# A change to a kernel

A Trainium2 kernel in raw Bass. Each change is traced through the code before it is run; then its result is given, and at the end why.

## The inputs

From the reference program:

~~~python
D_MODEL = 1024
BATCH = 1
SEQ = 256
DEPTH = 2
HEAD_DIM = 64
BLOCK = 128
SB_HEADS = 4
SB_WIDTH = SB_HEADS * HEAD_DIM
RW_HEADS = 4
RW_WIDTH = RW_HEADS * HEAD_DIM
DECAY_LORA = 64
AAA_LORA = 64
GATE_LORA = 160
RW_GN_EPS = 64e-5
SW_HEADS = 8
SW_KV_HEADS = 2
SW_WIDTH = SW_HEADS * HEAD_DIM
SW_KV_WIDTH = SW_KV_HEADS * HEAD_DIM
WINDOW = 128
MIX_WIDTH = SB_WIDTH + RW_WIDTH + SW_WIDTH
RW_IN_SIZES = (RW_WIDTH, RW_WIDTH, RW_WIDTH, DECAY_LORA, AAA_LORA, GATE_LORA)
RW_IN_WIDTH = 3 * RW_WIDTH + DECAY_LORA + AAA_LORA + GATE_LORA
IN_SIZES = (SB_WIDTH, SB_WIDTH, SB_WIDTH, RW_IN_WIDTH, SW_WIDTH, SW_KV_WIDTH, SW_KV_WIDTH)
IN_WIDTH = 3 * SB_WIDTH + RW_IN_WIDTH + SW_WIDTH + 2 * SW_KV_WIDTH
D_FF = 2816
NORM_EPS = 1e-6
kernel_name = "hybrid_sb_rwkv7_swa_macaron"
_drawn_inputs = setup_inputs
def setup_inputs(seed: int = 0) -> dict:
    key = jax.random.key(seed)
    ks = iter(jax.random.split(key, 32))
    nrm = lambda shape, s: jax.random.normal(next(ks), shape, jnp.float32) * s
    L, D = DEPTH, D_MODEL
    gain = lambda shape: 1.0 + nrm(shape, 0.05)
    return {
        "x": jax.random.normal(next(ks), (BATCH, SEQ, D), jnp.float32),
        "ffn1_norm": gain((L, D)),
        "ffn1_w_in": nrm((L, D, 2 * D_FF), D ** -0.5),
        "ffn1_w_out": nrm((L, D_FF, D), D_FF ** -0.5),
        "mix_norm": gain((L, D)),
        "mix_w_in": nrm((L, D, IN_WIDTH), D ** -0.5),
        "mix_w_out": nrm((L, MIX_WIDTH, D), MIX_WIDTH ** -0.5),
        "rw_mu": jax.random.uniform(next(ks), (L, RW_IN_WIDTH), jnp.float32),
        "rw_w0": nrm((L, RW_WIDTH), 0.5),
        "rw_w_up": nrm((L, DECAY_LORA, RW_WIDTH), 0.5 * DECAY_LORA ** -0.5),
        "rw_a0": nrm((L, RW_WIDTH), 0.5),
        "rw_a_up": nrm((L, AAA_LORA, RW_WIDTH), 0.5 * AAA_LORA ** -0.5),
        "rw_g_up": nrm((L, GATE_LORA, RW_WIDTH), GATE_LORA ** -0.5),
        "rw_k_k": 0.85 + nrm((L, RW_WIDTH), 0.05),
        "rw_k_a": 1.0 + nrm((L, RW_WIDTH), 0.05),
        "rw_r_k": nrm((L, RW_HEADS, HEAD_DIM), 0.1),
        "rw_gn_g": gain((L, RW_WIDTH)),
        "rw_gn_b": nrm((L, RW_WIDTH), 0.02),
        "sw_sinks": nrm((L, SW_HEADS), 0.5),
        "ffn2_norm": gain((L, D)),
        "ffn2_w_in": nrm((L, D, 2 * D_FF), D ** -0.5),
        "ffn2_w_out": nrm((L, D_FF, D), D_FF ** -0.5),
        "final_norm": gain((D,)),
    }
def setup_inputs(seed=0):
    import zlib
    import numpy as np
    out = dict(_drawn_inputs(seed))
    spreads = {}
    factors = {'rw_k_k': 8.0, 'rw_k_a': 2.7, 'rw_gn_g': 2.948, 'rw_gn_b': 8.0, 'sw_sinks': 2.701}
    for name, (base, spread) in spreads.items():
        noise = np.random.default_rng([zlib.crc32(name.encode()), seed]).standard_normal(out[name].shape)
        drawn = base * np.exp(spread * noise) if base else spread * noise
        out[name] = __import__('jax').numpy.asarray(drawn.astype(out[name].dtype))
    for name, factor in factors.items():
        out[name] = (out[name] * factor).astype(out[name].dtype)
    return out
~~~

## The kernel

This version passes the check below. Parts that the changes do not touch are left out, as marked.

~~~python
from contextlib import ExitStack
import concourse.bass as bass
from concourse import mybir
ALU = mybir.AluOpType
ACT = mybir.ActivationFunctionType
AX_X = mybir.AxisListType.X
F32 = mybir.dt.float32
F32R = mybir.dt.float32r
BF16 = mybir.dt.bfloat16
P = 128
BANK = 512
NORM_EPS = 1e-6
GN_EPS = 64e-5
WINDOW = 128
HD = 64
# ... lines 16 to 20 left out
):
    _, T, D = x.shape
    DEPTH, F, _ = ffn1_w_out.shape
    TT = T // P
    KT = D // P
    GW = 2 * P
    NG = F // GW
    C = rw_w0.shape[1]
    CT = C // P
    NH = C // HD
    SB = NH * HD
    LORA = rw_w_up.shape[1]
    GATE = rw_g_up.shape[1]
    GH = GATE // 2
# ... lines 35 to 37 left out
    SCALE = HD ** -0.5
    E05 = 0.6065306597126334
    assert T == 2 * P and F % GW == 0 and CT == 2 and NH == 4 and LORA == 64
    RW0 = 3 * SB
    SW0 = RW0 + 3 * C + 2 * LORA + GATE
    IN_COLS = [
        (RW0 + 3 * C, 2 * LORA + GATE),
# ... lines 45 to 51 stand in the diff
    NIN = len(IN_COLS)
# ... lines 53 to 61 stand in the diff
        def sb(name, shape, dt=F32):
            return ctx.enter_context(nc.sbuf_tensor(name, shape, dt))
        class Signal:
            def __init__(self, name, per_layer, before=0, step=1):
                self.sem = ctx.enter_context(nc.semaphore(name))
# ... lines 67 to 79 left out
        x_sb = sb("x_sb", [P, TT, D])
        xs = sb("xs", [P, TT, D])
        gain = sb("gain", [P, D])
        ssq = sb("ssq", [P, TT])
        meansq = sb("meansq", [P, TT])
        rstd = sb("rstd", [P, TT])
# ... lines 86 to 88 left out
        act_hi = sb("act_hi", [P, KT, T], F32R)
        act_lo = sb("act_lo", [P, KT, T], F32R)
        raw = [sb(f"raw{s}", [P, PIECE[s]]) for s in range(SLOTS)]
        w_hi = [sb(f"w_hi{s}", [P, PIECE[s]], F32R) for s in range(SLOTS)]
        w_lo = [sb(f"w_lo{s}", [P, PIECE[s]], F32R) for s in range(SLOTS)]
        silu = sb("silu", [P, 2 * T])
# ... lines 95 to 100 stand in the diff
        head_ones = sb("head_ones", [P, P])
        head_of = sb("head_of", [P, 2])
        before = sb("before", [P, 3 * P], BF16)
# ... lines 104 to 110 left out
        p_mug = sb("p_mug", [GH, 2])
# ... lines 112 to 115 left out
        g_up = sb("g_up", [GH, 2, C])
# ... lines 117 to 144 left out
        vx = sb("vx", [P, CT, T])
# ... lines 146 to 173 left out
        y_sq = view(hid, 0, TT, C)
        sbq = sb("sbq", [P, CT, T])
        sbk = view(vx[:].rearrange("p c t -> p (c t)"), 0, CT, T)
        sbv = view(low, 4 * T, TT, SB)
        xs_flat = xs[:].rearrange("p t d -> p (t d)")
# ... lines 179 to 186 left out
        sw_neg = sb("sw_neg", [P, 2, SWH])
        sw_es = sb("sw_es", [P, 2, SWH])
# ... lines 189 to 195 stand in the diff
        slots_free = ctx.enter_context(nc.semaphore("slots_free"))
        x_loaded = ctx.enter_context(nc.semaphore("x_loaded"))
        stored = ctx.enter_context(nc.semaphore("stored"))
        loaded = [Signal(f"loaded{s}", USES[s], step=16) for s in range(SLOTS)]
        hi_ready = [Signal(f"hi_ready{s}", USES[s]) for s in range(SLOTS)]
        split_ready = [Signal(f"split_ready{s}", USES[s], before=1) for s in range(SLOTS)]
        used = [Signal(f"used{s}", USES[s], before=1) for s in range(SLOTS)]
# ... lines 203 to 206 left out
        x_ready = Signal("x_ready", NORMS * TT, before=TT)
        ssq_ready = Signal("ssq_ready", NORMS * TT)
        rstd_ready = Signal("rstd_ready", NORMS * TT)
        xs_ready = Signal("xs_ready", NORMS * TT, before=1)
        xt_ready = Signal("xt_ready", NORMS * 4)
        act_hi_ready = Signal("act_hi_ready", NORMS * 4)
        act_ready = Signal("act_ready", NORMS * 4)
        silu_ready = Signal("silu_ready", 2 * NG)
        hid_ready = Signal("hid_ready", 2 * NG)
        hid_hi_ready = Signal("hid_hi_ready", 2 * NG)
        hid_split = Signal("hid_split", 2 * NG)
        y_ready = Signal("y_ready", NORMS)
# ... lines 219 to 221 left out
        proj_out = Signal("proj_out", NIN)
        gate_out = Signal("gate_out", 1)
        zeroed = Signal("zeroed", 6)
        shifted = Signal("shifted", 5)
# ... lines 226 to 284 left out
        pair_split = Signal("pair_split", TILE_PAIRS)
        rwt_out = Signal("rwt_out", TT)
# ... lines 287 to 295 stand in the diff
            return t[:].rearrange("p a b -> p (a b)")
        block = ctx.enter_context(nc.Block())
        @block.sync
        def _(sp):
            def gain_load(layer, norm, w):
                sp.wait_ge(slots_free, 1)
                sp.wait_ge(*xs_ready(layer, norm * TT))
                sp.dma_start(gain[:], w.to_broadcast([P, D])).then_inc(gain_loaded.sem, 16)
# ... lines 304 to 311 stand in the diff
                col = slot * F + i * GW
                load(layer, slot, ffn_use(ffn, slot, i), block3(raw[slot], KT, GW),
# ... lines 314 to 320 stand in the diff
                load_in(layer, ffn, w_in, 0, 1)
                load_in(layer, ffn, w_in, 1, 1)
                load_down(layer, ffn, w_out, 0)
                with sp.Fori(1, NG - 1) as i:
# ... lines 325 to 327 left out
                load_down(layer, ffn, w_out, NG - 1)
            def param_loads(layer):
                def par(dst, src):
                    sp.dma_start(dst, src).then_inc(params.sem, 16)
                rkv = slice(0, 3 * C)
                wa = slice(3 * C, 3 * C + 2 * LORA)
# ... lines 334 to 348 left out
            def mixer_loads(layer):
                w_in = mix_w_in.rearrange("l (k p) c -> l p k c", p=P)
                w_out = mix_w_out.rearrange("l (k p) c -> l p k c", p=P)
                for m in range(NMIX):
                    slot, use = mix_use(m)
                    if m < NIN:
                        c0, n = IN_COLS[m]
                        load(layer, slot, use, block3(raw[slot], KT, n), w_in[layer, :, :, c0:c0 + n])
                    else:
                        kt = OUT_KT[m - NIN]
                        load(layer, slot, use, block3(raw[slot], 2, D), w_out[layer, :, kt:kt + 2, :])
            with sp.Fori(0, DEPTH) as layer:
# ... lines 361 to 363 left out
                param_loads(layer)
                mixer_loads(layer)
# ... lines 366 to 374 stand in the diff
            def const(instruction):
                n_const[0] += 1
# ... lines 377 to 380 left out
            def rstd_of(layer, norm, chained_at=None):
                for t in range(TT):
                    pool.wait_ge(*ssq_ready(layer, norm * TT + t + 1))
                    ms = meansq[:, t:t + 1]
                    pool_chain.link(pool, layer if chained_at is None else chained_at,
                                    pool.tensor_tensor(ms, ssq[:, t:t + 1], eps[:, 0:1], ALU.add))
                    pool.tensor_tensor(rstd[:, t:t + 1], ms, minus_half[:, 0:1], ALU.pow) \
                        .then_inc(rstd_ready.sem, 1)
# ... lines 389 to 413 left out
            for i, n in enumerate(LEVELS):
                first = level_mask[:, i, :].rearrange("p (b r u) -> p b r u", r=2, u=n)[:, :, 0, :]
# ... lines 416 to 428 left out
            pool.memset(gn_eps[:], GN_EPS).then_inc(consts_ready, 1)
            pool.wait_ge(consts_ready, 1)
            def mixer(layer):
# ... lines 432 to 453 left out
                pool.tensor_tensor(
# ... lines 455 to 457 left out
                    ALU.mult).then_inc(bonus_v_ready.sem, 1)
                for q in range(TT):
                    pool.wait_ge(*y_var(layer, q + 1))
                    pool_chain.link(pool, layer, pool.tensor_tensor(
                        y_rstd[:, q, :], y_rstd[:, q, :], gn_eps[:, 0:NH], ALU.add))
                    pool.tensor_tensor(y_rstd[:, q, :], y_rstd[:, q, :], minus_half[:, 0:NH], ALU.pow) \
                        .then_inc(y_rstd_ready.sem, 1)
            with pool.Fori(0, DEPTH) as layer:
# ... lines 466 to 471 left out
        def _(act):
            def hi(layer, slot, use, n):
                act.wait_ge(*loaded[slot](layer, use + 1))
                act.wait_ge(*used[slot](layer, use))
# ... lines 476 to 494 stand in the diff
                    n = ffn * NG + i
                    act.wait_ge(*used[0](layer, ffn_use(ffn, 0, i) + 1))
# ... lines 497 to 517 stand in the diff
            def mixer(layer):
                def project_out(m, dst, src, scale=1.0):
                    piece_out(layer, m)
                    act.activation(dst, src, ACT.Copy, scale=scale).then_inc(proj_out.sem, 1)
                    if m + SLOTS < NMIX:
                        mix_hi(layer, m + SLOTS)
                def two(b):
                    return bank[b][:].rearrange("p (c t) -> p c t", c=2)
                piece_out(layer, 0)
                act.copy(gate_p[:, :, 1:], bank[2][0:GH, :].rearrange("p (c t) -> p c t", c=2)) \
                    .then_inc(gate_out.sem, 1)
                project_out(0, lora_p[:, 1:], bank[0][:, 0:T])
                project_out(1, k_p[:, :, 1:], two(1))
# ... lines 531 to 533 left out
                act.activation(sig_g[:], xg[:], ACT.Tanh, scale=0.5).then_inc(sig_ready.sem, 1)
                project_out(2, r_p[:, :, 1:], two(0))
                act.wait_ge(*params_pool(layer, 2))
                for n, s in ((0, sig_w), (1, sig_a)):
                    act.wait_ge(*lora_out(layer, n + 1))
                    for c in range(CT):
                        ins = act.activation(s[:, c, :], bank[3 + n][:, c * T:(c + 1) * T], ACT.Tanh,
                                             bias=p_half[:, n, c:c + 1], scale=0.5)
                    ins.then_inc(sig_ready.sem, 1)
# ... lines 543 to 554 stand in the diff
                act.wait_ge(*g_out(layer, 1))
                act.copy(g_tok[:], two(2)).then_inc(g_ready.sem, 1)
                project_out(7, swq[:, 0:2, :], two(1), SCALE)
                project_out(8, swq[:, 2:4, :], two(0), SCALE)
                piece_out(layer, 9)
                act_chain.link(act, layer, act.copy(swk[:, 0, :], bank[1][:, 0:T]))
                for half in range(2):
                    act.dma_start(swk[half * HD:(half + 1) * HD, 1, :],
                                  swk[(1 - half) * HD:(2 - half) * HD, 0, :]).then_inc(swk_swapped.sem, 16)
                project_out(9, swv[:], bank[1][:, T:].rearrange("p (c t) -> p c t", c=TT))
                act.wait_ge(*bk_out(layer, 1))
                act.copy(bk_tok[:], two(3)).then_inc(bk_ready.sem, 1)
# ... lines 567 to 582 left out
                def tiles_hi(pair, k0, n_out, signal):
                    act.wait_ge(*signal(layer, n_out))
                    act.copy(act_hi[:, k0:k0 + 2, :], two(0)).then_inc(pair_hi.sem, 1)
# ... lines 586 to 593 left out
                def sw_turn(h):
# ... lines 595 to 598 left out
                    act.copy(sw_pt[:, i, :], bank[6 + i][:, 0:3 * P]).then_inc(swt_ready.sem, 1)
                for slot in range(NSLOT):
                    for what, h in SLOT[slot]:
                        if what == "sbz":
                            sb_log(h)
                        elif what == "sbi":
                            sb_exp(h)
                        elif what == "sbout":
                            tiles_hi(0, 0, NH, sbo_out)
                        elif what == "swmax":
                            sw_sink()
                        elif what == "swe":
                            sw_exp(h)
                        elif what == "swt":
                            sw_turn(h)
# ... lines 614 to 619 stand in the diff
                sa_out_(0)
                sa_out_(1)
                for q in range(TT):
                    act.wait_ge(*rwt_out(layer, q + 1))
                    act.copy(act_hi[:, 2:4, q * P:(q + 1) * P],
                             bank[6 + q][:, 0:2 * P].rearrange("p (c t) -> p c t", c=CT)) \
                        .then_inc(rwt_hi.sem, 1)
# ... lines 627 to 641 stand in the diff
            def lo(layer, slot, use, n):
                dve.wait_ge(*hi_ready[slot](layer, use + 1))
                dve.tensor_tensor(w_lo[slot][:, 0:n], raw[slot][:, 0:n],
                                  w_hi[slot][:, 0:n].bitcast(F32), ALU.subtract) \
# ... lines 646 to 678 stand in the diff
                    dve.wait_ge(*silu_ready(layer, n + 1))
                    dve.wait_ge(*used[1](layer, ffn_use(ffn, 1, i) + 1))
                    if not isinstance(i, int) or i > 0:
                        dve.wait_ge(*hid_split(layer, n))
# ... lines 683 to 712 stand in the diff
                def shift(n, dst, src, mu):
                    dve.wait_ge(*shifted(layer, n))
                    for c, m in enumerate(mu):
                        at = (slice(None), c) if len(mu) > 1 else (slice(None),)
                        cur = src[:, c, 1:] if len(mu) > 1 else src[:, 1:]
                        ins = dve.scalar_tensor_tensor(dst[at], dst[at], m, cur, ALU.mult, ALU.add)
# ... lines 719 to 730 left out
                dve.tensor_tensor(kk_sq[:], kkr[:], kkr[:], ALU.mult).then_inc(kk_sq_ready.sem, 1)
# ... lines 732 to 773 left out
                dve.tensor_tensor(km[:], chunks(kd), neg[:], ALU.mult).then_inc(chan_ready.sem, 1)
# ... lines 775 to 797 left out
                for q in range(TT):
# ... lines 799 to 801 left out
                    dve.tensor_tensor(inv_t[:, mat4(q), :], over4(ident[:]), inv_t[:, mat4(q), :],
                                      ALU.subtract).then_inc(inv_ready.sem, 1)
# ... lines 804 to 821 left out
                def sw_bias(h):
                    slope = 2.0 ** (-8.0 * (h + 1) / SWH)
                    dve.wait_ge(*swz_out(layer, h + 1))
                    dve.scalar_tensor_tensor(sw_p[:, h, :], dist[:], -slope, bank[6 + h % NZ][:, 0:3 * P],
                                             ALU.mult, ALU.add).then_inc(swz_ready.sem, 1)
# ... lines 827 to 831 left out
                def sw_maxima():
# ... lines 833 to 836 left out
                    dve.tensor_tensor(sw_es[:], sinks[:].unsqueeze(1).to_broadcast([P, 2, SWH]), sw_max[:],
                                      ALU.subtract).then_inc(sw_max_ready.sem, 1)
                def sw_norm(half):
                    hs = slice(4 * half, 4 * half + 4)
                    dve.wait_ge(*swe_ready(layer, 4 * half + 4))
# ... lines 842 to 849 left out
                for slot in range(NSLOT):
                    lev, phase = slot // 2 + 1, slot % 2
                    for q in range(TT):
# ... lines 853 to 860 left out
                        else:
# ... lines 862 to 865 left out
                            dve.tensor_tensor(inv_t[:, mat4(q), :], inv_t[:, mat4(q), :],
                                              four(bank[2 + q]), ALU.subtract).then_inc(inv_ready.sem, 1)
# ... lines 868 to 900 left out
                def gate_heads(q):
# ... lines 902 to 904 left out
                    link(dve.tensor_tensor(y_c[:, q, :], y_c[:, q, :], gn[:, 1, :], ALU.add))
                    dve.wait_ge(*bonus_v_ready(layer, 1))
                    link(dve.tensor_tensor(y_c[:, q, :], y_c[:, q, :], bonus_v[:, q, :], ALU.add))
                    dve.wait_ge(*g_ready(layer, 1))
                    dve.tensor_tensor(y_c[:, q, :], y_c[:, q, :], g_tok[:, q, :], ALU.mult) \
# ... lines 910 to 913 left out
                for h in range(NH):
                    c, ch = h // 2, slice(HD * (h % 2), HD * (h % 2) + HD)
                    ins = dve.tensor_scalar(s0[ch, c, h % 2, :],
                                            bank[1][ch, BANK - C + c * HD:BANK - C + (c + 1) * HD],
                                            hop_decay[ch, c:c + 1], None, ALU.mult)
                ins.then_inc(s0_ready.sem, 1)
                group_norm(0)
# ... lines 921 to 926 stand in the diff
                    dve.wait_ge(*rwt_hi(layer, q + 1))
                    dst = (slice(None), slice(2, 4), slice(q * P, (q + 1) * P))
                    dve.tensor_tensor(act_lo[dst], bank[6 + q][:, 0:2 * P].rearrange("p (c t) -> p c t", c=CT),
                                      act_hi[dst].bitcast(F32), ALU.subtract).then_inc(rwt_split.sem, 1)
            for s in range(SLOTS):
                dve.engine_nop().then_inc(split_ready[s].sem, 1)
                dve.engine_nop().then_inc(used[s].sem, 1)
            dve.engine_nop().then_inc(xs_ready.sem, 1)
            dve.engine_nop().then_inc(slots_free, 1)
# ... lines 936 to 949 stand in the diff
                    .then_inc(params_pool.sem, 1)
# ... lines 951 to 961 stand in the diff
                w, a = [t[w_at] for t in w_parts], [t[x_at] for t in x_parts]
                for n, (i, j) in enumerate(((0, 0), (0, 1), (1, 0))):
                    lhs, rhs_ = (w[i], a[j]) if w_stationary else (a[i], w[j])
                    ins = pe.matmul(out_, lhs, rhs_, start=first and n == 0, stop=last and n == 2)
                return ins
            def weights(slot, n, width):
# ... lines 968 to 1028 stand in the diff
                    pe.wait_ge(*split_ready[slot](layer, use + 1))
# ... lines 1030 to 1048 stand in the diff
                    for c in range(CT):
                        ins = pe.matmul(bank[3 + n][:, c * T:(c + 1) * T], wa_up[w, c * P:(c + 1) * P], r,
                                        start=True, stop=True)
                    ins.then_inc(lora_out.sem, 1)
                two_tiles(3)
# ... lines 1054 to 1056 left out
                two_tiles(4)
                pe.wait_ge(*mixed(layer, 5))
                for q in range(TT):
                    for c in range(CT):
                        ins = pe.transpose(bank[5][:, q * C + c * P:q * C + (c + 1) * P],
                                           vx[:, c, q * P:(q + 1) * P], ident[:])
# ... lines 1063 to 1070 left out
                slot, done, b = piece(6)
                for t in range(TT):
                    ins = token_major(slot, 256, 0, SB, t, b[:, t * SB:(t + 1) * SB])
                ins.then_inc(done, 1)
# ... lines 1075 to 1087 left out
                slot, done, b = piece(9)
# ... lines 1089 to 1091 left out
                ins.then_inc(done, 1)
# ... lines 1093 to 1204 left out
                def project_back(m, t):
                    slot, use = mix_use(m)
                    k0 = OUT_KT[m - NIN]
                    if t == 0:
                        pe.wait_ge(*split_ready[slot](layer, use + 1))
                    for half in range(2):
                        for j in range(2):
                            ins = parts(Y_B[2 * t + half][:], weights(slot, 2, D), act_parts,
                                        (ALL, j, slice(half * BANK, (half + 1) * BANK)),
                                        (ALL, k0 + j, slice(t * P, (t + 1) * P)),
                                        m == NIN and j == 0, m == NMIX - 1 and j == 1, False)
                    if t == 0:
                        if m == NMIX - 1:
                            ins.then_inc(y_ready.sem, 1)
                    else:
                        ins.then_inc(used[slot].sem, 1)
# ... lines 1221 to 1263 left out
                def turn_heads(q):
# ... lines 1265 to 1267 left out
                    for c in range(CT):
                        ins = pe.transpose(bank[6 + q][:, c * P:(c + 1) * P], y_c[:, q, c * P:(c + 1) * P],
                                           ident[:])
# ... lines 1271 to 1274 left out
                project_back(10, 0)
                solve(0)
                project_back(10, 1)
                next_state()
                read_out(0)
                project_back(11, 0)
                solve_rhs(1)
                project_back(11, 1)
                solve(1)
# ... lines 1284 to 1299 stand in the diff
    [("sbz", 0), ("sbz", 1)],
    [("sbi", 0), ("sbi", 1)],
# ... lines 1302 to 1332 left out
~~~

## The check

Each version is built for the chip and then run in the instruction-level simulator with its race detector on. The run must end, and the outputs must be finite and agree with the reference within bounds. A version can fail by a data race, a semaphore race, a deadlock, NaN or inf, wrong values, a read of memory that it has not written, or a refusal by the build. The simulator fills memory that was never written with NaN and refuses most reads of bytes that still belong to an earlier tile. The race detector takes semaphore waits and drains, with what follows from them, as order. Queue order serves between TensorE's matmuls and transposes, except in the row-tile case below; on another engine it does not order a compute instruction's write after an earlier compute instruction's read, whatever the distance. It also counts as data races, when nothing orders them, two engines on one PSUM bank and 32-partition quadrant, reads included; two matmuls from different row tiles of one tiling mode into one bank and quadrant; and two Pool instructions in which different Q7 cores both read or both write the same 16 partitions, the cores being counted from each operand's start partition. A wait on an engine's compute instruction covers its earlier compute instructions. Most reads of SBUF or PSUM bytes last written under another tensor's name are refused, padding included.

## Change 1, to the kernel above

~~~diff
--- before.py
+++ after.py
@@ -45,7 +45,7 @@
         (RW0 + C, C),
         (RW0, C),
         (RW0 + 2 * C, C),
-        (0, SB), (SB, SB), (2 * SB, SB),
+        (SB, SB), (0, SB), (2 * SB, SB),
         (SW0, 256), (SW0 + 256, 256),
         (SW0 + 512, 256),
     ]
@@ -53,9 +53,11 @@
     OUT_KT = [0, 4, 6, 2]
     NMIX = NIN + len(OUT_KT)
     SLOTS = 3
-    MIX_USES = [len(range(s, NMIX, SLOTS)) for s in range(SLOTS)]
-    USES = [2 * NG + m for m in MIX_USES]
-    PIECE = [KT * max(n for _, n in IN_COLS[s::SLOTS]) for s in range(SLOTS)]
+    FFN_USES = [NG + 1, NG, NG - 1]
+    MIX_SLOT = [(m + 1) % SLOTS for m in range(NMIX)]
+    MIX_USES = [MIX_SLOT.count(s) for s in range(SLOTS)]
+    USES = [2 * f + m for f, m in zip(FFN_USES, MIX_USES)]
+    PIECE = [KT * max([n for (_, n), at in zip(IN_COLS, MIX_SLOT) if at == s]) for s in range(SLOTS)]
     NORMS = 3
     ctx = ExitStack()
     with ctx:
@@ -95,6 +97,7 @@
         hid = sb("hid", [P, 2 * T])
         hid_hi = sb("hid_hi", [P, 2, T], F32R)
         hid_lo = sb("hid_lo", [P, 2, T], F32R)
+        last_hi, last_lo = [t[:, 0:2 * TT, P:] for t in (act_hi, act_lo)]
         ident = sb("ident", [P, P])
         ones = sb("ones", [P, P])
         suffix = sb("suffix", [P, P])
@@ -189,7 +192,7 @@
         sw_den = sb("sw_den", [P, 2, SWH])
         bank = [ctx.enter_context(nc.psum_tensor(f"bank{i}", [P, BANK], F32)) for i in range(8)]
         GATE_B, UP_B, Y_B = bank[0], bank[1], bank[2:6]
-        TR_B = [bank[6], bank[7], bank[0], bank[1]]
+        TR_B = bank[6:8]
         consts = ctx.enter_context(nc.semaphore("consts"))
         ident_ready = ctx.enter_context(nc.semaphore("ident_ready"))
         consts_ready = ctx.enter_context(nc.semaphore("consts_ready"))
@@ -287,9 +290,14 @@
         rwt_hi = Signal("rwt_hi", TT)
         rwt_split = Signal("rwt_split", TT)
         def mix_use(m):
-            return m % SLOTS, NG + m // SLOTS
+            slot = MIX_SLOT[m]
+            return slot, FFN_USES[slot] + MIX_SLOT[:m].count(slot)
         def ffn_use(ffn, slot, i):
-            return (0 if ffn == 0 else NG + MIX_USES[slot]) + i
+            return (0 if ffn == 0 else FFN_USES[slot] + MIX_USES[slot]) + i
+        def down_slot(i):
+            return (0, NG) if isinstance(i, int) and i == NG - 1 else (2, i)
+        def ffn_order(ffn):
+            return (1, 0) if ffn == 0 else (0, 1)
         def block3(t, n, width):
             return t[:, 0:n * width].rearrange("p (k c) -> p k c", k=n)
         def wide(t):
@@ -304,8 +312,10 @@
             def row(w, layer):
                 return w[bass.ds(layer, 1), :]
             def load(layer, slot, use, dst, src):
+                sem, value = split_ready[slot](layer, use)
+                value = sp.snap(value)
                 sp.wait_ge(slots_free, 1)
-                sp.wait_ge(*split_ready[slot](layer, use))
+                sp.wait_ge(sem, value)
                 sp.dma_start(dst, src).then_inc(loaded[slot].sem, 16)
             def load_in(layer, ffn, w, slot, i):
                 src = w.rearrange("l (k p) c -> l p k c", p=P)
@@ -314,7 +324,8 @@
                      src[layer, :, :, bass.ds(col, GW)])
             def load_down(layer, ffn, w, i):
                 src = w.rearrange("l (g k p) c -> l p g k c", k=2, p=P)
-                load(layer, 2, ffn_use(ffn, 2, i), block3(raw[2], 2, D), src[layer, :, i, :, :])
+                slot, use = down_slot(i)
+                load(layer, slot, ffn_use(ffn, slot, use), block3(raw[slot], 2, D), src[layer, :, i, :, :])
             def ffn_loads(layer, ffn, w_in, w_out):
                 load_in(layer, ffn, w_in, 0, 0)
                 load_in(layer, ffn, w_in, 1, 0)
@@ -366,9 +377,10 @@
                 gain_load(layer, 2, row(ffn2_norm, layer))
                 ffn_loads(layer, 1, ffn2_w_in, ffn2_w_out)
             gain_load(DEPTH, 0, final_norm.rearrange("(a d) -> a d", a=1))
-            sp.wait_ge(*xs_ready(DEPTH, TT))
-            sp.dma_start(out.rearrange("b (t p) d -> p (b t) d", p=P), xs[:]).then_inc(stored, 16)
-            sp.wait_ge(stored, 16)
+            for t in range(TT):
+                sp.wait_ge(*xs_ready(DEPTH, t + 1))
+                sp.dma_start(out[0, t * P:(t + 1) * P, :], xs[:, t, :]).then_inc(stored, 16)
+            sp.wait_ge(stored, 16 * TT)
         @block.gpsimd
         def _(pool):
             n_const = [0]
@@ -476,19 +488,20 @@
                 act.copy(w_hi[slot][:, 0:n], raw[slot][:, 0:n]).then_inc(hi_ready[slot].sem, 1)
             def ffn_hi(layer, ffn, slot, i):
                 hi(layer, slot, ffn_use(ffn, slot, i), KT * GW)
+            def down_hi(layer, ffn, i):
+                slot, use = down_slot(i)
+                ffn_hi(layer, ffn, slot, use)
             def mix_hi(layer, m):
                 slot, use = mix_use(m)
                 hi(layer, slot, use, KT * IN_COLS[m][1] if m < NIN else 2 * D)
-            def norm_squares(layer, norm):
-                for t in range(TT):
-                    act.wait_ge(*x_ready(layer, (norm - 1) * TT + t + 1))
-                    act.activation(xs[:, t, :], x_sb[:, t, :], ACT.Square, scale=D ** -0.5,
-                                   accum_out=ssq[:, t:t + 1]).then_inc(ssq_ready.sem, 1)
-            def norm_hi(layer, norm):
-                for b in range(4):
-                    t, k0 = b // 2, 4 * (b % 2)
-                    act.wait_ge(*xt_ready(layer, norm * 4 + b + 1))
-                    act.copy(act_hi[:, k0:k0 + 4, t * P:(t + 1) * P],
+            def norm_squares(layer, norm, t):
+                act.wait_ge(*x_ready(layer, (norm - 1) * TT + t + 1))
+                act.activation(xs[:, t, :], x_sb[:, t, :], ACT.Square, scale=D ** -0.5,
+                               accum_out=ssq[:, t:t + 1]).then_inc(ssq_ready.sem, 1)
+            def norm_hi(layer, norm, t):
+                for b in range(2):
+                    act.wait_ge(*xt_ready(layer, norm * 4 + 2 * t + b + 1))
+                    act.copy(act_hi[:, 4 * b:4 * b + 4, t * P:(t + 1) * P],
                              TR_B[b][:].rearrange("p (k t) -> p k t", k=4)).then_inc(act_hi_ready.sem, 1)
             def ffn(layer, ffn):
                 def gate(i):
@@ -497,21 +510,17 @@
                     if not isinstance(i, int) or i > 0:
                         act.wait_ge(*hid_ready(layer, n))
                     act.activation(silu[:], GATE_B[:], ACT.Silu).then_inc(silu_ready.sem, 1)
-                ffn_hi(layer, ffn, 0, 0)
-                norm_squares(layer, 2 * ffn)
-                ffn_hi(layer, ffn, 1, 0)
-                norm_hi(layer, 2 * ffn)
                 gate(0)
                 ffn_hi(layer, ffn, 0, 1)
                 ffn_hi(layer, ffn, 1, 1)
                 with act.Fori(1, NG - 1) as i:
-                    ffn_hi(layer, ffn, 2, i - 1)
+                    down_hi(layer, ffn, i - 1)
                     gate(i)
                     ffn_hi(layer, ffn, 0, i + 1)
                     ffn_hi(layer, ffn, 1, i + 1)
-                ffn_hi(layer, ffn, 2, NG - 2)
+                down_hi(layer, ffn, NG - 2)
                 gate(NG - 1)
-                ffn_hi(layer, ffn, 2, NG - 1)
+                down_hi(layer, ffn, NG - 1)
             def piece_out(layer, m):
                 slot, use = mix_use(m)
                 act.wait_ge(*used[slot](layer, use + 1))
@@ -543,12 +552,12 @@
                 project_out(3, v_p[:, :, 1:], two(1))
                 act.wait_ge(*kk_max(layer, 1))
                 act.activation(kk_norm[:], kk_norm[:], ACT.Sqrt).then_inc(kk_sqrt.sem, 1)
-                project_out(4, sbq[:], two(0), SCALE)
+                project_out(4, sbk[:], two(0))
                 act.wait_ge(*cum_ready(layer, 2))
                 act.activation(pos[:], cumc[:], ACT.Exp, scale=-1.0).then_inc(decay_ready.sem, 1)
                 act.activation(neg[:], cumc[:, :, 1:], ACT.Exp).then_inc(decay_ready.sem, 1)
                 act.activation(hop_decay[:], hop[:], ACT.Exp, scale=-1.0).then_inc(decay_ready.sem, 1)
-                project_out(5, sbk[:], two(1))
+                project_out(5, sbq[:], two(1), SCALE)
                 act.wait_ge(*v_out(layer, 1))
                 act.copy(v_tok[:], two(5)).then_inc(v_ready.sem, 1)
                 project_out(6, sbv[:], two(0))
@@ -614,6 +623,7 @@
                         elif what == "swout":
                             tiles_hi(1 + h, 4 + 2 * h, 4 * (h + 1), swo_out)
                 mix_hi(layer, 13)
+                ffn_hi(layer, 1, ffn_order(1)[0], 0)
                 def sa_out_(q):
                     act.wait_ge(*sa_out(layer, q + 1))
                     act.copy(sa[:, q, :], bank[7][:, 0:C]).then_inc(sa_ready.sem, 1)
@@ -627,15 +637,29 @@
             for t in range(TT):
                 act.dma_start(x_sb[:, t, :], x[0, t * P:(t + 1) * P, :]).then_inc(x_loaded, 16)
             with act.Fori(0, DEPTH) as layer:
+                ffn_hi(layer, 0, ffn_order(0)[0], 0)
+                norm_squares(layer, 0, 0)
+                norm_hi(layer, 0, 0)
+                norm_squares(layer, 0, 1)
+                ffn_hi(layer, 0, ffn_order(0)[1], 0)
+                norm_hi(layer, 0, 1)
                 ffn(layer, 0)
                 mix_hi(layer, 0)
+                norm_squares(layer, 1, 0)
                 mix_hi(layer, 1)
-                norm_squares(layer, 1)
+                norm_hi(layer, 1, 0)
+                norm_squares(layer, 1, 1)
+                norm_hi(layer, 1, 1)
                 mix_hi(layer, 2)
-                norm_hi(layer, 1)
                 mixer(layer)
+                norm_squares(layer, 2, 0)
+                ffn_hi(layer, 1, ffn_order(1)[1], 0)
+                norm_hi(layer, 2, 0)
+                norm_squares(layer, 2, 1)
+                norm_hi(layer, 2, 1)
                 ffn(layer, 1)
-            norm_squares(DEPTH, 0)
+            for t in range(TT):
+                norm_squares(DEPTH, 0, t)
             act_chain.ended()
         @block.vector
         def _(dve):
@@ -646,33 +670,35 @@
                     .then_inc(split_ready[slot].sem, 1)
             def ffn_lo(layer, ffn, slot, i):
                 lo(layer, slot, ffn_use(ffn, slot, i), KT * GW)
+            def down_lo(layer, ffn, i):
+                slot, use = down_slot(i)
+                ffn_lo(layer, ffn, slot, use)
             def mix_lo(layer, m):
                 slot, use = mix_use(m)
                 lo(layer, slot, use, KT * IN_COLS[m][1] if m < NIN else 2 * D)
-            def norm_scale(layer, norm):
+            def norm_scale(layer, norm, t):
                 dve.wait_ge(*gain_loaded(layer, norm + 1))
-                for t in range(TT):
-                    dve.wait_ge(*rstd_ready(layer, norm * TT + t + 1))
-                    dve.scalar_tensor_tensor(xs[:, t, :], x_sb[:, t, :], rstd[:, t:t + 1], gain[:],
-                                             ALU.mult, ALU.mult).then_inc(xs_ready.sem, 1)
-            def norm_lo(layer, norm):
-                for b in range(4):
-                    t, k0 = b // 2, 4 * (b % 2)
-                    dst = (slice(None), slice(k0, k0 + 4), slice(t * P, (t + 1) * P))
-                    dve.wait_ge(*act_hi_ready(layer, norm * 4 + b + 1))
+                dve.wait_ge(*rstd_ready(layer, norm * TT + t + 1))
+                dve.scalar_tensor_tensor(xs[:, t, :], x_sb[:, t, :], rstd[:, t:t + 1], gain[:],
+                                         ALU.mult, ALU.mult).then_inc(xs_ready.sem, 1)
+            def norm_lo(layer, norm, t):
+                for b in range(2):
+                    dst = (slice(None), slice(4 * b, 4 * b + 4), slice(t * P, (t + 1) * P))
+                    dve.wait_ge(*act_hi_ready(layer, norm * 4 + 2 * t + b + 1))
                     dve.tensor_tensor(act_lo[dst], TR_B[b][:].rearrange("p (k t) -> p k t", k=4),
                                       act_hi[dst].bitcast(F32), ALU.subtract).then_inc(act_ready.sem, 1)
-            def residual(layer, norm, scale, last_slot, last_use):
-                for t in range(TT):
-                    if t == 0:
-                        dve.wait_ge(*y_ready(layer, norm + 1))
-                    else:
-                        dve.wait_ge(*used[last_slot](layer, last_use + 1))
-                    for half in range(2):
-                        cols = slice(half * BANK, (half + 1) * BANK)
-                        ins = dve.scalar_tensor_tensor(x_sb[:, t, cols], Y_B[2 * t + half][:], scale,
-                                                       x_sb[:, t, cols], ALU.mult, ALU.add)
-                    ins.then_inc(x_ready.sem, 1)
+            def residual(layer, norm, t):
+                if t == 0:
+                    dve.wait_ge(*y_ready(layer, norm + 1))
+                else:
+                    slot, use = mix_use(NMIX - 1) if norm == 1 else (0, ffn_use(norm // 2, 0, NG))
+                    dve.wait_ge(*used[slot](layer, use + 1))
+                for half in range(2):
+                    cols = slice(half * BANK, (half + 1) * BANK)
+                    ins = dve.scalar_tensor_tensor(x_sb[:, t, cols], Y_B[2 * t + half][:],
+                                                   1.0 if norm == 1 else 0.5, x_sb[:, t, cols],
+                                                   ALU.mult, ALU.add)
+                ins.then_inc(x_ready.sem, 1)
             def ffn(layer, ffn):
                 def hidden(i):
                     n = ffn * NG + i
@@ -683,30 +709,30 @@
                     dve.tensor_tensor(hid[:], UP_B[:], silu[:], ALU.mult).then_inc(hid_ready.sem, 1)
                 def hidden_split(i):
                     n = ffn * NG + i
+                    own = isinstance(i, int) and i == NG - 1
+                    h, l = (last_hi, last_lo) if own else (hid_hi[:], hid_lo[:])
+                    whole = hid[:].rearrange("p (a b) -> p a b", a=2 * TT if own else 2)
                     dve.wait_ge(*hid_ready(layer, n + 1))
-                    dve.wait_ge(*used[2](layer, ffn_use(ffn, 2, i)))
-                    dve.tensor_copy(wide(hid_hi), hid[:]).then_inc(hid_hi_ready.sem, 1)
+                    if not own:
+                        dve.wait_ge(*used[2](layer, ffn_use(ffn, 2, i)))
+                    dve.tensor_copy(h, whole).then_inc(hid_hi_ready.sem, 1)
                     dve.wait_ge(*hid_hi_ready(layer, n + 1))
-                    dve.tensor_tensor(wide(hid_lo), hid[:], wide(hid_hi).bitcast(F32), ALU.subtract) \
+                    dve.tensor_tensor(l, whole, h.bitcast(F32), ALU.subtract) \
                         .then_inc(hid_split.sem, 1)
-                ffn_lo(layer, ffn, 0, 0)
-                norm_scale(layer, 2 * ffn)
-                ffn_lo(layer, ffn, 1, 0)
-                norm_lo(layer, 2 * ffn)
                 ffn_lo(layer, ffn, 0, 1)
                 hidden(0)
                 ffn_lo(layer, ffn, 1, 1)
                 with dve.Fori(1, NG - 1) as i:
                     hidden_split(i - 1)
-                    ffn_lo(layer, ffn, 2, i - 1)
+                    down_lo(layer, ffn, i - 1)
                     ffn_lo(layer, ffn, 0, i + 1)
                     hidden(i)
                     ffn_lo(layer, ffn, 1, i + 1)
                 hidden_split(NG - 2)
-                ffn_lo(layer, ffn, 2, NG - 2)
+                down_lo(layer, ffn, NG - 2)
                 hidden(NG - 1)
-                ffn_lo(layer, ffn, 2, NG - 1)
                 hidden_split(NG - 1)
+                down_lo(layer, ffn, NG - 1)
             def mixer(layer):
                 def link(ins):
                     dve_chain.link(dve, layer, ins)
@@ -921,6 +947,7 @@
                 negate_rhs(1)
                 gate_heads(0)
                 mix_lo(layer, 13)
+                ffn_lo(layer, 1, ffn_order(1)[0], 0)
                 group_norm(1)
                 gate_heads(1)
                 for q in range(TT):
@@ -936,14 +963,23 @@
             dve.wait_ge(x_loaded, 16 * TT)
             for _ in range(TT):
                 dve.engine_nop().then_inc(x_ready.sem, 1)
+            norm_scale(0, 0, 0)
             with dve.Fori(0, DEPTH) as layer:
+                norm_lo(layer, 0, 0)
+                ffn_lo(layer, 0, ffn_order(0)[0], 0)
+                norm_scale(layer, 0, 1)
+                ffn_lo(layer, 0, ffn_order(0)[1], 0)
+                norm_lo(layer, 0, 1)
                 ffn(layer, 0)
                 mix_lo(layer, 0)
+                residual(layer, 0, 0)
+                norm_scale(layer, 1, 0)
+                residual(layer, 0, 1)
+                norm_lo(layer, 1, 0)
                 mix_lo(layer, 1)
-                residual(layer, 0, 0.5, 2, ffn_use(0, 2, NG - 1))
-                norm_scale(layer, 1)
+                norm_scale(layer, 1, 1)
+                norm_lo(layer, 1, 1)
                 mix_lo(layer, 2)
-                norm_lo(layer, 1)
                 dve.wait_ge(*params(layer, NPAR))
                 dve.tensor_scalar(p_half[:], p_vec[:, 0:2, :], 0.5, None, ALU.mult).then_inc(params_pool.sem, 1)
                 dve.tensor_scalar(p_1mka[:], p_vec[:, 3, :], -1.0, 1.0, ALU.mult, ALU.add) \
@@ -951,11 +987,19 @@
                 dve.wait_ge(*params_pool(layer, 2))
                 dve.wait_ge(consts_ready, 1)
                 mixer(layer)
-                residual(layer, 1, 1.0, *mix_use(NMIX - 1))
+                residual(layer, 1, 0)
+                norm_scale(layer, 2, 0)
+                residual(layer, 1, 1)
+                norm_lo(layer, 2, 0)
+                ffn_lo(layer, 1, ffn_order(1)[1], 0)
+                norm_scale(layer, 2, 1)
+                norm_lo(layer, 2, 1)
                 ffn(layer, 1)
-                residual(layer, 2, 0.5, 2, ffn_use(1, 2, NG - 1))
+                residual(layer, 2, 0)
+                norm_scale(layer + 1, 0, 0)
+                residual(layer, 2, 1)
             dve_chain.ended()
-            norm_scale(DEPTH, 0)
+            norm_scale(DEPTH, 0, 1)
         @block.tensor
         def _(pe):
             def parts(out_, w_parts, x_parts, w_at, x_at, first, last, w_stationary):
@@ -968,61 +1012,80 @@
                 return [block3(t[slot], n, width) for t in (w_hi, w_lo)]
             act_parts = [act_hi[:], act_lo[:]]
             ALL = slice(None)
-            def feature_major(slot, width, col, m, out_):
+            def feature_major(slot, width, col, m, out_, tokens=ALL):
                 for k in range(KT):
-                    ins = parts(out_, weights(slot, KT, width), act_parts, (ALL, k, slice(col, col + m)),
-                                (ALL, k, ALL), k == 0, k == KT - 1, True)
+                    ins = parts(out_[:, tokens], weights(slot, KT, width), act_parts,
+                                (ALL, k, slice(col, col + m)), (ALL, k, tokens), k == 0, k == KT - 1, True)
                 return ins
+            def tile_of(t):
+                return slice(t * P, (t + 1) * P)
             def token_major(slot, width, col, n, t, out_):
                 for k in range(KT):
                     ins = parts(out_, weights(slot, KT, width), act_parts, (ALL, k, slice(col, col + n)),
                                 (ALL, k, slice(t * P, (t + 1) * P)), k == 0, k == KT - 1, False)
                 return ins
-            def norm_turn(layer, norm):
-                for b in range(4):
-                    t, k0 = b // 2, 4 * (b % 2)
-                    if b % 2 == 0:
-                        pe.wait_ge(*xs_ready(layer, norm * TT + t + 1))
+            def norm_turn(layer, norm, t):
+                pe.wait_ge(*xs_ready(layer, norm * TT + t + 1))
+                for b in range(2):
                     for k in range(4):
                         ins = pe.transpose(TR_B[b][:, k * P:(k + 1) * P],
-                                           xs[:, t, (k0 + k) * P:(k0 + k + 1) * P], ident[:])
+                                           xs[:, t, (4 * b + k) * P:(4 * b + k + 1) * P], ident[:])
                     ins.then_inc(xt_ready.sem, 1)
-                pe.wait_ge(*act_ready(layer, norm * 4 + 4))
+            def turned(layer, norm, t):
+                pe.wait_ge(*act_ready(layer, norm * 4 + 2 * t + 2))
+            def first_products(layer, norm, one, two):
+                norm_turn(layer, norm, 0)
+                turned(layer, norm, 0)
+                one(0)
+                norm_turn(layer, norm, 1)
+                two(0)
+                turned(layer, norm, 1)
+                one(1)
+                two(1)
             def ffn(layer, ffn):
-                def product(slot, i, out_):
+                def product(slot, i, tokens=ALL, last=True):
                     pe.wait_ge(*split_ready[slot](layer, ffn_use(ffn, slot, i) + 1))
+                    out_ = (GATE_B, UP_B)[slot]
                     for j in range(2):
-                        ins = feature_major(slot, GW, j * P, P, out_[:, j * T:(j + 1) * T])
-                    ins.then_inc(used[slot].sem, 1)
-                def up_and_gate(i, first=False):
+                        ins = feature_major(slot, GW, j * P, P, out_[:, j * T:(j + 1) * T], tokens)
+                    if last:
+                        ins.then_inc(used[slot].sem, 1)
+                def up_and_gate(i):
                     n = ffn * NG + i
-                    if not first:
-                        pe.wait_ge(*silu_ready(layer, n))
-                    product(0, i, GATE_B)
-                    if not first:
-                        pe.wait_ge(*hid_ready(layer, n))
-                    product(1, i, UP_B)
-                def down(i, first=False, last=False):
-                    pe.wait_ge(*hid_split(layer, ffn * NG + i + 1))
-                    pe.wait_ge(*split_ready[2](layer, ffn_use(ffn, 2, i) + 1))
+                    pe.wait_ge(*silu_ready(layer, n))
+                    product(0, i)
+                    pe.wait_ge(*hid_ready(layer, n))
+                    product(1, i)
+                def down(i, t, first=False, last=False):
+                    slot, use = down_slot(i)
+                    if t == 0:
+                        pe.wait_ge(*hid_split(layer, ffn * NG + i + 1))
+                        pe.wait_ge(*split_ready[slot](layer, ffn_use(ffn, slot, use) + 1))
+                    for half in range(2):
+                        for j in range(2):
+                            ins = parts(Y_B[2 * t + half][:], weights(slot, 2, D),
+                                        [last_hi, last_lo] if last else [hid_hi[:], hid_lo[:]],
+                                        (ALL, j, slice(half * BANK, (half + 1) * BANK)),
+                                        (ALL, TT * j + t, ALL) if last else (ALL, j, tile_of(t)),
+                                        first and j == 0, last and j == 1, False)
+                    if t == TT - 1:
+                        ins.then_inc(used[slot].sem, 1)
+                    elif last:
+                        ins.then_inc(y_ready.sem, 1)
+                one, two = [lambda t, slot=slot: product(slot, 0, tile_of(t), t == TT - 1)
+                            for slot in ffn_order(ffn)]
+                first_products(layer, 2 * ffn, one, two)
+                up_and_gate(1)
+                for t in range(TT):
+                    down(0, t, first=True)
+                with pe.Fori(2, NG - 1) as i:
+                    up_and_gate(i)
                     for t in range(TT):
-                        for half in range(2):
-                            for j in range(2):
-                                ins = parts(Y_B[2 * t + half][:], weights(2, 2, D), [hid_hi[:], hid_lo[:]],
-                                            (ALL, j, slice(half * BANK, (half + 1) * BANK)),
-                                            (ALL, j, slice(t * P, (t + 1) * P)),
-                                            first and j == 0, last and j == 1, False)
-                            if last and half == 1 and t < TT - 1:
-                                ins.then_inc(y_ready.sem, 1)
-                    ins.then_inc(used[2].sem, 1)
-                norm_turn(layer, 2 * ffn)
-                up_and_gate(0, first=True)
-                up_and_gate(1)
-                down(0, first=True)
-                with pe.Fori(2, NG) as i:
-                    up_and_gate(i)
-                    down(i - 1)
-                down(NG - 1, last=True)
+                        down(i - 1, t)
+                up_and_gate(NG - 1)
+                for t in range(TT):
+                    down(NG - 2, t)
+                    down(NG - 1, t, last=True)
             def mixer(layer):
                 def piece(m):
                     slot, use = mix_use(m)
@@ -1030,19 +1093,24 @@
                     if m >= 2 and m < NIN:
                         pe.wait_ge(*proj_out(layer, m - 1))
                     return slot, used[slot].sem, bank[m % 2]
-                def two_tiles(m):
+                def two_tiles(m, tokens=ALL, last=True):
                     slot, done, b = piece(m)
                     for j in range(2):
-                        ins = feature_major(slot, 256, j * P, P, b[:, j * T:(j + 1) * T])
-                    ins.then_inc(done, 1)
-                slot, done, b = piece(0)
-                width = IN_COLS[0][1]
-                feature_major(slot, width, 0, P, b[:, 0:T])
-                for j in range(2):
-                    ins = feature_major(slot, width, P + j * GH, GH, bank[2][0:GH, j * T:(j + 1) * T])
-                ins.then_inc(done, 1)
-                two_tiles(1)
+                        ins = feature_major(slot, 256, j * P, P, b[:, j * T:(j + 1) * T], tokens)
+                    if last:
+                        ins.then_inc(done, 1)
+                def low_rank(t):
+                    slot, done, b = piece(0)
+                    width = IN_COLS[0][1]
+                    feature_major(slot, width, 0, P, b[:, 0:T], tile_of(t))
+                    for j in range(2):
+                        ins = feature_major(slot, width, P + j * GH, GH, bank[2][0:GH, j * T:(j + 1) * T],
+                                            tile_of(t))
+                    if t == TT - 1:
+                        ins.then_inc(done, 1)
+                first_products(layer, 1, low_rank, lambda t: two_tiles(1, tile_of(t), t == TT - 1))
                 two_tiles(2)
+                pe.wait_ge(consts_ready, 1)
                 pe.wait_ge(*params(layer, NPAR))
                 pe.wait_ge(*tw_ready(layer, 1))
                 for n, (w, r) in enumerate(((slice(0, LORA), tw[:]), (slice(LORA, P), xwa[LORA:P, :]))):
@@ -1284,16 +1352,15 @@
                 project_back(12, 0)
                 read_out(1)
                 turn_heads(0)
+                pe.wait_ge(*rwt_split(layer, 1))
+                project_back(13, 0)
                 project_back(12, 1)
                 turn_heads(1)
-                for q in range(TT):
-                    pe.wait_ge(*rwt_split(layer, q + 1))
-                    project_back(13, q)
+                pe.wait_ge(*rwt_split(layer, 2))
+                project_back(13, 1)
             pe.wait_ge(ident_ready, 1)
             with pe.Fori(0, DEPTH) as layer:
                 ffn(layer, 0)
-                norm_turn(layer, 1)
-                pe.wait_ge(consts_ready, 1)
                 mixer(layer)
                 ffn(layer, 1)
 SLOT = [
~~~

### Trace

1. Hunks in order.
 - `IN_COLS`: pieces 4 and 5 swap column bases.
 - `FFN_USES`, `MIX_SLOT`, `USES`, `PIECE`: new slot rotation and semaphore bases.
 - `last_hi/last_lo`: views of `act_hi/act_lo`.
 - `TR_B` shrinks to banks 6 and 7.
 - `mix_use`, `ffn_use`, `down_slot`, `ffn_order`: slot and use numbers.
 - SP: snapped wait value, down load through `down_slot`, output stored per tile.
 - ACT: per-tile squares and hi copies; `project_out` 4 and 5 swapped; an early `ffn_hi(layer, 1, 0, 0)` after `mix_hi(layer, 13)`; new top loop.
 - DVE: per-tile norm and residual, last hidden split into `last_*`, early `ffn_lo`, reordered loop.
 - PE: per-tile products, `first_products`, split `down`, `low_rank`, and a new tail for `project_back(13, ...)`.

2. Slot numbers. F = 2816 and GW = 256 give NG = 11. NIN = 10 and NMIX = 14. `MIX_SLOT` for m = 0..13 is 1,2,0,1,2,0,1,2,0,1,2,0,1,2. `MIX_USES` is 4, 5, 5. `FFN_USES` is 12, 11, 10, so `USES` is 28, 27, 25. Slot 0 carries gate pieces 0..10 and the last down piece as use 11. Slot 2 carries down 0..9. All uses are numbered without a gap.

3. Sizes. Slot 1 holds m = 0 with width 2*64+160 = 288, so 8*288 = 2304 columns. Slots 0 and 2 hold 256-wide pieces, so 2048 columns, which also fits 2*D. Before, slot 0 was the wide one; the total is unchanged.

4. Is the column swap consistent? m = 4 now takes (SB, SB), the key columns, and `project_out(4, sbk[:], two(0))` reads bank 4 % 2 = 0. m = 5 takes the query columns into `sbq` with SCALE from bank 1. Values agree. `sbk` is a view of `vx`, and its copy is now earlier. PE reads `vx` in the transposes to bank 5 after piece 4's products. Piece 4's `used` is raised by `two_tiles(4)`, and those transposes come after it.

5. Is `sbk` overwriting `vx` too early, then? ACT's `project_out(4)` follows the `kk_max` wait and needs piece 4's `used`. DVE writes `vx` in its shift of the v piece (`mixed(layer, 5)`), and PE reads it afterwards. The printed ACT lines between contain `kk_max(layer, 1)`, `project_out(4, sbk...)`, and only then `cum_ready(layer, 2)` and `v_out(layer, 1)`. In the old order `sbk` was written after the `cum_ready` wait and piece 5's `used`, which PE raises after the transposes. In the new order nothing printed puts the transposes of `vx` before the write of `sbk`: piece 4's increment lies before them in PE's stream. The ACT copy also targets the same `[P, CT, T]` bytes. DVE's placement of `kk_max` relative to the v shift is in left-out lines, but PE's read is after `two_tiles(4)` in any case. ACT waits `used` of piece 4, then writes; PE may still be reading. This is an overlap that only a hidden wait on PE's side could close, and a PE wait cannot hold back ACT. It is a possible race, to be ranked later.

6. Last hidden block. `last_hi` is `act_hi[:, 0:4, 128:]`, shape [128, 4, 128]. `whole` with a = 4 puts hid columns j*256 + t*128 in row 2*j + t, matching `TT * j + t`. PE's last read of `act_*` is `up_and_gate(10)`; `hidden(10)` waits `used[1]` for use 10, and `hidden_split(10)` waits `hid_ready`. The overwrite is ordered.

7. PSUM. The norm turns use banks 6 and 7 twice. `norm_turn(1)` in `first_products` follows `turned(0)`, which waits `act_ready` for both earlier banks. `norm_turn(layer, 1, 0)` writes banks 6 and 7 while `residual(layer, 0, 1)` may read banks 4 and 5; of the banks 0 and 2 that `low_rank(0)` writes, bank 2 was read before `xs_ready` of tile 0. Different banks. The half-token groups restart with `start` on disjoint columns after the earlier group of that bank has ended, so clearing bits changes no finished data. The Trainium skill's PSUM page says only bits are cleared.

8. Layer end. `norm_scale(layer + 1, 0, 0)` needs squares from ACT's next trip, which first runs `ffn_hi` on slot 1. SP reaches that load after slot 0's, whose split (`down_lo(10)`) was issued before the residual. For the last layer ACT leaves the loop and runs `norm_squares(DEPTH, 0, t)`. No cycle there.

9. The early hi copy. Which use does it wait for? `ffn_use(1, 0, 0)` = 12 + 4 = 16. `hi` does `act.wait_ge(*used[slot](layer, use))`, so all 16 earlier uses of slot 0 in this layer must be used. The last of them is `mix_use(11)` = (0, 12 + 3), use 15. Its increment is in `project_back(11, 1)`, `ins.then_inc(used[slot].sem, 1)`.

10. What stands before that on PE? The printed order is `project_back(10, 0)`, `solve(0)`, `project_back(10, 1)`, `next_state()`, `read_out(0)`, `project_back(11, 0)`, `solve_rhs(1)`, `project_back(11, 1)`. By contrast `mix_hi(13)` needs slot 2's m = 10, raised right after `solve(0)`, so that wait is met.

11. What stands after it on ACT? `sa_out_(0)`: wait `sa_out(layer, 1)`, copy bank 7 to `sa[:, 0, :]`, raise `sa_ready`. It is issued only after `ffn_hi` has passed its wait. `sa` of block 0 is the delta-rule solution, which the state hop and the read-out of block 0 both consume. The bodies of `next_state` and `read_out` are left out. PE's operand comes from SBUF and the printed writer of `sa` is this ACT copy, so a correct base must hold PE on `sa_ready` there. `solve_rhs(1)` also needs the hopped state.

12. The circle: ACT at `used[0]` for m = 11; PE before `project_back(11, 1)`, in `next_state` or `read_out(0)`, at `sa_ready`; `sa_ready` behind ACT's wait. ACT runs its stream in order, so nothing breaks it. It holds in layer 0, on every schedule. The DVE `ffn_lo` sits after `gate_heads(0)` and cannot help.

13. Weighing. The cycle of steps 9 to 12 is certain given the recurrence's use of `sa`. The overlap in step 5 is earlier in the layer and could be reported first if the detector sees it, but hidden ACT or DVE waits, such as what precedes `kk_max`, may bear on it. A cycle that stops every run ranks above it. Forecast: the kernel hangs in the first layer's mixer.

Verdict before the run: it deadlocks (chance of passing: 6 in 100).

### Result

The version failed with a data race.

~~~text
RaceCondition: Single-core race (core 0)
WRITE(vx) without proper synchronization with prior op WRITE(vx) which is Pool instruction #78, but this WRITE is only synchronized with Pool instructions through #77.
Prior Instruction I-619 :  PL TensorTensor wait:S[proj_out]>=R[Pool_tmp_616] out=[dt.float32@vx_set:[[512, 128], [1, 512]]] in=[dt.float32@early_set+1799:[[3072, 128], [257, 2], [1, 256]], dt.float32@early_set+1800:[[3072, 128], [257, 2], [1, 256]]] op=AluOpType.subtract  update:S[shifted]++1
Current Instruction I-941 : ACT Activation wait:S[used2]>=R[Activation_tmp_938] out=[dt.float32@vx_set:[[512, 128], [1, 512]]] in=[dt.float32@bank0_set:[[512, 128], [1, 512]], 0, 1, 0] func=ActivationFunctionType.Copy  update:S[proj_out]++1
~~~

## Trying a fix

Step 5 found the early `sbk` write: I-941 is `project_out(4, sbk[:], two(0))` over `vx`; I-619, Pool #78, is an earlier `vx` write, beyond ACT's coverage of #77. Restoring pieces 4 and 5 restores the old order. Steps 9 to 12 likewise require moving `ffn_hi` behind `sa_out_(0)`.

~~~diff
--- before.py
+++ after.py
@@ -46,5 +46,5 @@
         (RW0, C),
         (RW0 + 2 * C, C),
-        (SB, SB), (0, SB), (2 * SB, SB),
+        (0, SB), (SB, SB), (2 * SB, SB),
         (SW0, 256), (SW0 + 256, 256),
         (SW0 + 512, 256),
@@ -553,10 +553,10 @@
                 act.wait_ge(*kk_max(layer, 1))
                 act.activation(kk_norm[:], kk_norm[:], ACT.Sqrt).then_inc(kk_sqrt.sem, 1)
-                project_out(4, sbk[:], two(0))
+                project_out(4, sbq[:], two(0), SCALE)
                 act.wait_ge(*cum_ready(layer, 2))
                 act.activation(pos[:], cumc[:], ACT.Exp, scale=-1.0).then_inc(decay_ready.sem, 1)
                 act.activation(neg[:], cumc[:, :, 1:], ACT.Exp).then_inc(decay_ready.sem, 1)
                 act.activation(hop_decay[:], hop[:], ACT.Exp, scale=-1.0).then_inc(decay_ready.sem, 1)
-                project_out(5, sbq[:], two(1), SCALE)
+                project_out(5, sbk[:], two(1))
                 act.wait_ge(*v_out(layer, 1))
                 act.copy(v_tok[:], two(5)).then_inc(v_ready.sem, 1)
@@ -624,9 +624,9 @@
                             tiles_hi(1 + h, 4 + 2 * h, 4 * (h + 1), swo_out)
                 mix_hi(layer, 13)
-                ffn_hi(layer, 1, ffn_order(1)[0], 0)
                 def sa_out_(q):
                     act.wait_ge(*sa_out(layer, q + 1))
                     act.copy(sa[:, q, :], bank[7][:, 0:C]).then_inc(sa_ready.sem, 1)
                 sa_out_(0)
+                ffn_hi(layer, 1, ffn_order(1)[0], 0)
                 sa_out_(1)
                 for q in range(TT):
~~~

The `sbk` write again follows `cum_ready` and piece 5, as in the passing kernel. With `sa_out_(0)` issued first, PE can likely pass `next_state` and reach `project_back(11, 1)`, which frees slot 0 before `solve(1)` needs ACT again. Counts and space stay unchanged. The remaining risk is a fault in the new norm, tail or layer-end order, where left-out lines share bytes; the printed waits appear to cover those places. Chance of passing: 77 in 100.

The patched version passed the check.

The pass confirms that restoring pieces 4 and 5 removes the race; the patched version was not run on a chip. This cures it and gives up the column swap. "likewise require moving `ffn_hi`" claims more than was run: the move was never tested alone, and the circle rests on the left-out bodies of `next_state` and `read_out`. ACT now holds `ffn_hi` back until after `sa_out_(0)`.

## Why change 1 failed

A wait covers only what its increment follows. On PE, `two_tiles(4)` raises piece 4's `used` before `pe.wait_ge(*mixed(layer, 5))` and the transposes of `vx`. Before the change the key copy came after the `cum_ready` wait and piece 5's `used`. PE's lines for piece 5 are left out; its increment was likely raised after both, and so covered Pool's write, the shift and PE's reads.

The code allows the keys to land before v is transposed, or Pool to overwrite them. The Trainium skill's overview calls unsynchronised access by independent engines a real hazard, so a chip can give wrong results too. A chip run: not run.

The trace in hindsight. Step 5 reached the right line and the right missing order, but saw only PE's read as the other side; the reported partner is Pool's earlier write of `vx`. It wrote that "only a hidden wait on PE's side could close" the overlap and in the same sentence showed that such a wait cannot hold ACT.

Step 13 then ranked the race below the cycle because "hidden ACT or DVE waits, such as what precedes `kk_max`" might bear on it, although it noted that the overlap comes earlier in the layer.

Step 13 called the cycle of steps 9 to 12 certain given the recurrence's use of `sa`, but that `next_state` or `read_out` waits for `sa_ready` stands in left-out bodies. It is likely, and not shown by a run: the race stopped the failing version first, and the patched version already has `ffn_hi(layer, 1, ffn_order(1)[0], 0)` between `sa_out_(0)` and `sa_out_(1)`. Its numbers (use 16, use 15, m = 11) hold.

To carry over. When a change moves a write into an aliased buffer to an earlier pipeline piece, list every writer and reader of the old name, and check that each one which must come first is covered by some wait or drain before the moved write, directly or through other engines' waits (between TensorE's matmuls and transposes queue order serves, except in the row-tile case). Here the increment of piece 4 came before the `mixed` wait and the reads, which piece 5's increment had likely covered.
